# A change to a kernel

A Trainium2 kernel in Tile for eight cores. Each change is traced through the code before it is run; then its result is given, and at the end why.

## The inputs

From the reference program:

~~~python
D_MODEL = 1024
BATCH = 1
SEQ = 256
DEPTH = 1
MOBA_HEADS = 8
MOBA_HEAD_DIM = 64
MOBA_BLOCK = 256
MOBA_TOPK = 3
MOBA_Q_CHUNK = 64
RG_WIDTH = D_MODEL
RG_BLOCKS = 16
RG_BLOCK_DIM = RG_WIDTH // RG_BLOCKS
RG_CONV = 4
RG_C = 8.0
RG_A_MIN = 0.9
RG_A_MAX = 0.999
DIFF_HEADS = 4
DIFF_HEAD_DIM = 64
DIFF_Q_BLOCK = 128
D_FF = 2816
FFN_CONV = 3
N_BRANCHES = 3
RMS_EPS = 1e-6
MOBA_WIDTH = MOBA_HEADS * MOBA_HEAD_DIM
DIFF_QK_WIDTH = DIFF_HEADS * 2 * DIFF_HEAD_DIM
DIFF_V_WIDTH = DIFF_HEADS * 2 * DIFF_HEAD_DIM
IN_WIDTHS = (MOBA_WIDTH, MOBA_WIDTH, MOBA_WIDTH, DIFF_QK_WIDTH, DIFF_QK_WIDTH, DIFF_V_WIDTH, RG_WIDTH, RG_WIDTH, N_BRANCHES * D_MODEL)
IN_COLS = sum(IN_WIDTHS)
kernel_name = 'hybrid_moba_rglru_diffattn_convffn'
_first_inputs = setup_float32
_narrow_inputs = setup_float32
~~~

## The kernel

This version passes the check below.

~~~python
import numpy as np
from concourse import mybir
import concourse.bass as bass
from concourse.replica_groups import get_cc_xor_peer_info
bf = mybir.dt.bfloat16
f32 = mybir.dt.float32
f32r = mybir.dt.float32r
ALU = mybir.AluOpType
AF = mybir.ActivationFunctionType
W8 = ("core_a", "core_b", "hbm")
GROUPS = [list(range(8))]
EPS = 1e-6
NEG = -1.0e30
LNEXP = "natural_log_exp_and_others"
GELU = "gelu_apprx_tanh_and_others"
def input_shard_spec():
    return {
        "rg_conv_w": (None, None, W8),
        "rg_conv_b": (None, W8),
        "rg_b_a": (None, W8),
        "rg_b_x": (None, W8),
        "rg_lambda": (None, W8),
        "rg_w_a": (None, W8, None, None),
        "rg_w_x": (None, W8, None, None),
        "w_branch_a": (None, None, W8),
        "w_branch_b": (None, None, W8),
        "w_branch_c": (None, None, W8),
        "w_out": (None, None, W8),
        "ffn_down": (None, W8, None),
    }
def kernel(tc, ins, outs):
    nc = tc.nc
    slopes = np.zeros((8, 128, 4), np.float32)
    for r in range(8):
        slopes[r, :, 0] = 2.0 ** -(r + 1)
        slopes[r, :, 1] = 2.0 ** (-2.0 * (r // 2 + 1))
        slopes[r, :, 2] = 1 - r % 2
        slopes[r, :, 3] = -(r % 2)
    t_slopes = nc.inline_tensor(slopes, name="c_slopes")
    gsum = np.kron(np.full((8, 8), 1.0 / 1024, np.float32), np.eye(16, dtype=np.float32))
    t_gsum = nc.inline_tensor(gsum, name="c_gsum")
    with tc.sbuf_pool(name="sb", bufs=1) as pool, tc.psum_pool(name="ps", bufs=1) as pp:
        with tc.manual_schedule():
            _body(tc, ins, outs[0], pool, pp, t_slopes, t_gsum)
def _body(tc, ins, out, pool, pp, t_slopes, t_gsum):
    nc = tc.nc
    V, A, P, T, S = nc.vector, nc.scalar, nc.gpsimd, nc.tensor, nc.sync
    cnt = [0]
    def sbt(shape, dt=f32, name=None):
        cnt[0] += 1
        return pool.tile(shape, dt, name=name or f"t{cnt[0]}")
    def ps(shape=(128, 512), dt=f32, tag="mm", bufs=4):
        cnt[0] += 1
        return pp.tile(list(shape), dt, name=f"p{cnt[0]}", tag=tag, bufs=bufs)
    def pq(shape=(128, 512), dt=f32):
        return ps(shape, dt, tag="pd")
    xt = sbt([128, 2, 1024], bf)
    xv = ins["x"][0].rearrange("(t p) d -> p t d", p=128)
    gmix = sbt([128, 8], bf)
    S.dma_start(out=xt[:, 0, :], in_=xv[:, 0, :])
    A.dma_start(out=gmix[:], in_=ins["norm_mix_g"][0].rearrange("(p k) -> p k", k=8))
    A.dma_start(out=xt[:, 1, :], in_=xv[:, 1, :])
    A.preload_act_table_set(LNEXP)
    pid = S.partition_id()
    head = S.snap(pid // 2)
    win = ins["w_in"][0].rearrange("(p k) n -> p k n", k=8)
    w_qk = sbt([128, 8, 128], bf)
    w_dqk = sbt([128, 8, 128], bf)
    w_v = sbt([128, 8, 192], bf)
    w_rx = sbt([128, 8, 128], bf)
    w_rg = sbt([128, 8, 128], bf)
    w_g = sbt([128, 3, 8, 128], bf)
    slp = sbt([128, 4], f32)
    vb = sbt([128, 8], bf)
    vb2 = sbt([128, 9], bf)
    wab = sbt([128, 2, 64], bf)
    xs = sbt([128, 2, 128], bf)
    fc = sbt([4, 704], bf)
    cw, cb = ins["ffn_conv_w"][0], ins["ffn_conv_b"]
    S.dma_start(out=w_rx[:], in_=win[:, :, bass.ds(pid * 128 + 3072, 128)])
    S.dma_start(out=wab[:, 0], in_=ins["rg_w_a"][0].rearrange("b p c -> (b p) c"))
    S.dma_start(out=wab[:, 1], in_=ins["rg_w_x"][0].rearrange("b p c -> (b p) c"))
    S.dma_start(out=w_dqk[:, :, 0:64], in_=win[:, :, bass.ds(pid * 64 + 1536, 64)])
    S.dma_start(out=w_dqk[:, :, 64:128], in_=win[:, :, bass.ds(pid * 64 + 2048, 64)])
    S.dma_start(out=w_qk[:, :, 0:64], in_=win[:, :, bass.ds(pid * 64, 64)])
    S.dma_start(out=w_qk[:, :, 64:128], in_=win[:, :, bass.ds(pid * 64 + 512, 64)])
    lqs = ("diff_lq1", "diff_lk1", "diff_lq2", "diff_lk2")
    def lq_load(i):
        S.dma_start(out=vb2[0:64, 4 + i:5 + i], in_=ins[lqs[i]].rearrange("o c -> c o"))
    S.dma_start(out=w_v[:, :, 0:64], in_=win[:, :, bass.ds(pid * 64 + 1024, 64)])
    S.dma_start(out=slp[:], in_=t_slopes[bass.ds(pid, 1), :, :].rearrange("o p c -> (o p) c"))
    lq_load(0)
    S.dma_start(out=w_v[:, :, 64:192], in_=win[:, :, bass.ds(head * 128 + 2560, 128)])
    for i in (1, 2, 3):
        lq_load(i)
    S.dma_start(out=w_rg[:], in_=win[:, :, bass.ds(pid * 128 + 4096, 128)])
    S.dma_start(out=vb2[:, 3:4], in_=ins["diff_subln_g"].rearrange("o c -> c o"))
    for i in range(3):
        S.dma_start(out=w_g[:, i], in_=win[:, :, bass.ds(pid * 128 + 5120 + i * 1024, 128)])
    S.dma_start(out=vb2[:, 0:3], in_=ins["b_gate"][0].rearrange("(i c) -> c i", i=3)[bass.ds(pid * 128, 128), :])
    w_ba = sbt([128, 4, 128], bf)
    S.dma_start(out=w_ba[:], in_=ins["w_branch_a"][0].rearrange("(p k) n -> p k n", k=4))
    w_bc = sbt([128, 4, 128], bf)
    S.dma_start(out=w_bc[:], in_=ins["w_branch_c"][0].rearrange("(h p) n -> p h n", p=128))
    w_bb = sbt([128, 8, 128], bf)
    S.dma_start(out=w_bb[:], in_=ins["w_branch_b"][0].rearrange("(p k) n -> p k n", k=8))
    blocks = [(0, 128), (128, 128), (256, 96), (352, 128), (480, 128), (608, 96)]
    w_o = sbt([128, 8, 128], bf)
    w_up = sbt([128, 8, 704], bf)
    upv = ins["ffn_up"][0].rearrange("(p k) n -> p k n", k=8)
    w_d = sbt([128, 3, 1024], bf)
    gs = sbt([128, 128], f32)
    gfin = sbt([128, 128], bf)
    zw = sbt([128, 512], bf)
    V.memset(zw[:], 0.0)
    epst = sbt([128, 1], f32)
    V.memset(epst[:], EPS)
    neghalf = sbt([128, 1], f32)
    V.memset(neghalf[:], -0.5)
    onesf = sbt([128, 128], f32)
    V.memset(onesf[:], 1.0)
    onesm = sbt([128, 1], bf)
    V.memset(onesm[:], 1.0 / 1024)
    onesd = sbt([128, 128], bf)
    V.memset(onesd[:], 1.0 / 128)
    rxp = sbt([128, 259], bf)
    V.memset(rxp[:, 0:3], 0.0)
    up = sbt([128, 6, 258], bf)
    V.memset(up[:, :, 0:2], 0.0)
    vpid = V.partition_id()
    vhalf = V.snap(vpid % 2)
    ident = sbt([128, 128], f32)
    P.memset(ident[:], 0.0)
    P.affine_select(out=ident[:], in_=ident[:], pattern=[[-1, 128]], compare_op=ALU.not_equal, fill=1.0, base=0, channel_multiplier=1)
    identb = sbt([128, 128], bf)
    P.tensor_copy(identb[:], ident[:])
    P.dma_start(out=vb[:, 7:8], in_=ins["rg_lambda"].rearrange("o c -> c o"))
    P.dma_start(out=vb[:, 0:4], in_=ins["rg_conv_w"][0].rearrange("j c -> c j"))
    P.dma_start(out=vb[:, 4:5], in_=ins["rg_conv_b"].rearrange("o c -> c o"))
    P.dma_start(out=vb[:, 5:6], in_=ins["rg_b_a"].rearrange("o c -> c o"))
    P.dma_start(out=vb[:, 6:7], in_=ins["rg_b_x"].rearrange("o c -> c o"))
    strip = sbt([128, 384], bf)
    P.iota(strip[:], [[1, 384]], base=-128, channel_multiplier=-1, allow_small_or_imprecise_dtypes=True)
    P.affine_select(out=strip[:], in_=strip[:], pattern=[[-1, 384]], compare_op=ALU.is_ge, fill=NEG, base=128, channel_multiplier=1)
    vc = sbt([128, 8], f32)
    sp = sbt([128, 7], f32)
    nb = sbt([128, 2], f32)
    P.tensor_scalar(sp[:, 1:2], vb[:, 7:8], 0.0, -2.0, ALU.max, ALU.mult)
    P.tensor_tensor(sp[:, 1:2], sp[:, 1:2], vb[:, 7:8], ALU.add)
    P.tensor_scalar(sp[:, 0:1], vb[:, 7:8], -1.0, 0.0, ALU.mult, ALU.max)
    wbd = sbt([128, 2, 128], bf)
    P.memset(wbd[:], 0.0)
    ppid = P.partition_id()
    sid = sbt([128, 2, 128], bf)
    E = sbt([128, 1024], bf)
    r_qk = sbt([128, 8, 128], f32r)
    r_dqk = sbt([128, 8, 128], f32r)
    hr = sbt([128, 8, 256], f32r)
    hb = sbt([128, 8, 256], bf)
    ya_all = sbt([128, 4, 256], bf)
    yb_all = sbt([128, 8, 256], bf)
    yc_all = sbt([128, 8, 128], bf)
    m_all = [sbt([128, 8, 128], bf) for _ in range(2)]
    x_all = [sbt([128, 8, 128], bf) for _ in range(2)]
    q_all = sbt([8, 256], f32r)
    ones8 = sbt([8, 128], f32r)
    V.tensor_copy(ones8[:], onesf[0:8, :])
    red = [sbt([128, 8, 128], bf) for _ in range(2)]
    f_all = [sbt([128, 8, 128], bf) for _ in range(2)]
    part = [sbt([128, 1024], bf) for _ in range(2)]
    o_in = sbt([128, 128], f32)
    with tc.collective(
        replica_groups=GROUPS,
        shared_outs=[ya_all[:], yb_all[:], yc_all[:], q_all[:], o_in[:]] + [t[:] for t in m_all + x_all + f_all + red],
        sems=13,
    ) as cc:
        P.tensor_copy(r_dqk[:], w_dqk[:])
        P.tensor_copy(vc[:, 4:5], vb[:, 4:5])
        P.tensor_scalar(nb[:], vb[:, 5:7], -1.0, None, ALU.mult)
        for b in range(2):
            P.tensor_copy(wbd[b * 64:(b + 1) * 64, :, b * 64:(b + 1) * 64], wab[b * 64:(b + 1) * 64])
        for i in (1, 0):
            P.tensor_scalar(sid[:, i], identb[:], slp[:, i:i + 1], None, ALU.mult)
        lpr = sbt([64, 2], f32)
        P.tensor_tensor(lpr[:, 0:1], vb2[0:64, 4:5], vb2[0:64, 5:6], ALU.mult)
        P.tensor_tensor(lpr[:, 1:2], vb2[0:64, 6:7], vb2[0:64, 7:8], ALU.mult)
        def warm(n, cols=512):
            for _ in range(n):
                w = ps()
                T.matmul(w[:, 0:cols], lhsT=zw[:, 0:128], rhs=zw[:, 0:cols], start=True, stop=True)
        warm(5)
        junk = sbt([128, 2, 1024], bf)
        ssq = sbt([128, 2], f32)
        A.activation(junk[:, 0], xt[:, 0], AF.Square, accum_out=ssq[:, 0:1])
        A.activation(junk[:, 1], xt[:, 1], AF.Square, accum_out=ssq[:, 1:2])
        xtv = xt[:].rearrange("s t (p k) -> s t k p", k=8)
        rst = sbt([128, 2], f32)
        A.activation(rst[:], ssq[:], AF.Ln, bias=epst[:], scale=1.0 / 1024)
        A.activation(rst[:], rst[:], AF.Exp, scale=-0.5)
        for t in range(2):
            for h in range(2):
                tp = pq((128, 4, 128), bf)
                for k in range(4):
                    T.transpose(tp[:, k, :], xtv[:, t, 4 * h + k, :], identb[:])
                ks = slice(4 * h, 4 * h + 4)
                V.tensor_tensor(hr[:, ks, t * 128:(t + 1) * 128], tp[:],
                                gmix[:, ks].unsqueeze(2).to_broadcast([128, 4, 128]), ALU.mult)
        warm(2)
        dr = sbt([128, 2, 128], f32)
        for t in range(2):
            A.activation(dr[:, t], ident[:], AF.Copy, scale=rst[:, t:t + 1])
        V.tensor_copy(hb[:, 0:5], hr[:, 0:5])
        A.copy(hb[:, 5:8], hr[:, 5:8])
        def proj(w, h):
            p = ps()
            for k in range(8):
                T.matmul(p[:, 0:256], lhsT=w[:, k, :], rhs=h[:, k, :], start=(k == 0), stop=(k == 7))
            return p
        dg = sbt([128, 4, 128], bf)
        V.tensor_tensor(dg[:], identb[:].unsqueeze(1).to_broadcast([128, 4, 128]),
                        vb[:, 0:4].unsqueeze(2).to_broadcast([128, 4, 128]), ALU.mult)
        p_rb = ps()
        for t in range(2):
            T.matmul(p_rb[:, t * 128:(t + 1) * 128], lhsT=onesf[:], rhs=dr[:, t], start=True, stop=True)
        rb = sbt([128, 256], f32)
        V.tensor_copy(rb[:], p_rb[:, 0:256])
        A.activation(sp[:, 1:2], sp[:, 1:2], AF.Exp)
        A.activation(sp[:, 3:4], sp[:, 1:2], AF.Ln, bias=1.0)
        p_rx = proj(w_rx, hb)
        V.tensor_tensor(rxp[:, 3:259], p_rx[:, 0:256], rb[:], ALU.mult)
        p_xr = pq()
        for j in range(4):
            T.matmul(p_xr[:, 0:256], lhsT=dg[:, j], rhs=rxp[:, j:j + 256], start=(j == 0), stop=(j == 3))
        xr = sbt([128, 256], bf)
        A.activation(xr[:], p_xr[:, 0:256], AF.Identity, bias=vc[:, 4:5])
        def part_proj(p, w, h, ks):
            for k in ks:
                T.matmul(p[:, 0:256], lhsT=w[:, k, :], rhs=h[:, k, :], start=(k == 0), stop=(k == 7))
        p_dqk = ps()
        p_ri = ps()
        part_proj(p_dqk, r_dqk, hr, range(6))
        T.matmul(p_ri[:, 0:256], lhsT=wbd[:, 0], rhs=xr[:], start=True, stop=True)
        T.matmul(p_ri[:, 256:512], lhsT=wbd[:, 1], rhs=xr[:], start=True, stop=True)
        part_proj(p_dqk, r_dqk, hr, range(6, 8))
        ri = sbt([128, 512], f32)
        A.activation(ri[:, 0:256], p_ri[:, 0:256], AF.Exp, bias=nb[:, 0:1], scale=-1.0)
        A.activation(ri[:, 256:512], p_ri[:, 256:512], AF.Exp, bias=nb[:, 1:2], scale=-1.0)
        V.tensor_scalar(sp[:, 2:3], sp[:, 1:2], 1.0, -1.0, ALU.add, ALU.add)
        V.tensor_tensor(sp[:, 2:3], sp[:, 1:2], sp[:, 2:3], ALU.subtract)
        V.tensor_tensor(sp[:, 3:4], sp[:, 2:3], sp[:, 3:4], ALU.add)
        V.tensor_tensor(sp[:, 3:4], sp[:, 0:1], sp[:, 3:4], ALU.add)
        V.tensor_scalar(sp[:, 4:5], sp[:, 3:4], -8.0, None, ALU.mult)
        V.tensor_copy(r_qk[:], w_qk[:])
        V.tensor_scalar(ri[:], ri[:], 1.0e38, 1.0, ALU.min, ALU.add)
        A.activation(ri[:], ri[:], AF.Ln)
        A.activation(ri[:], ri[:], AF.Exp, scale=-1.0)
        def qk_evac(p):
            q = sbt([64, 256], f32r)
            k = sbt([64, 256], f32r)
            V.scalar_tensor_tensor(q[:], p[0:64, 0:256], 0.125, rb[0:64, :], ALU.mult, ALU.mult)
            V.tensor_tensor(k[:], p[64:128, 0:256], rb[64:128, :], ALU.mult)
            return q, k
        def scores(q, k, i):
            s0, s1 = pq(), pq()
            T.matmul(s0[:, 0:128], lhsT=sid[:, i], rhs=strip[:, 128:256], start=True, stop=False)
            T.matmul(s0[:, 0:128], lhsT=q[:, 0:128], rhs=k[:, 0:128], start=False, stop=True)
            T.matmul(s1[:, 0:256], lhsT=sid[:, i], rhs=strip[:, 0:256], start=True, stop=False)
            T.matmul(s1[:, 0:256], lhsT=q[:, 128:256], rhs=k[:], start=False, stop=True)
            return s0, s1
        dqT, dkT = qk_evac(p_dqk)
        p_qk = ps()
        part_proj(p_qk, r_qk, hr, range(4))
        dps = scores(dqT, dkT, 1)
        part_proj(p_qk, r_qk, hr, range(4, 8))
        def sm_max(p):
            nm = sbt([128, 1], f32)
            V.tensor_reduce(nm[:], p, mybir.AxisListType.X, ALU.max, negate=True)
            return nm
        def sm_exp(p, nm, n, l):
            e = sbt([128, n], bf)
            A.activation(e[:], p, AF.Exp, bias=nm[:], accum_out=l)
            return e
        nm2 = sm_max(dps[0][:, 0:128])
        nm3 = sm_max(dps[1][:, 0:256])
        aa = sbt([128, 256], f32)
        A.activation(aa[:], ri[:, 0:256], AF.Exp, scale=sp[:, 4:5])
        ld = sbt([128, 2], f32)
        d0 = sm_exp(dps[0][:, 0:128], nm2, 128, ld[:, 0:1])
        d1 = sm_exp(dps[1][:, 0:256], nm3, 256, ld[:, 1:2])
        ix = sbt([128, 256], f32)
        P.tensor_tensor(ix[:], ri[:, 256:512], xr[:], ALU.mult)
        for i in range(2):
            P.dma_start(out=fc[0:3, i * 352:(i + 1) * 352], in_=cw[:, bass.ds(ppid * 352 + i * 2816, 352)])
            P.dma_start(out=fc[3:4, i * 352:(i + 1) * 352], in_=cb[:, bass.ds(ppid * 352 + i * 2816, 352)])
        qT, kT = qk_evac(p_qk)
        pvs = []
        def values(t):
            p = ps()
            for k in range(8):
                T.matmul(p[:, 0:192], lhsT=hb[:, k, t * 128:(t + 1) * 128], rhs=w_v[:, k, :], start=(k == 0), stop=(k == 7))
            pvs.append(p)
        values(0)
        v0 = sbt([128, 192], bf)
        v1 = sbt([128, 192], bf)
        v_sb = [v0, v1]
        p_l = ps()
        T.matmul(p_l[:, 0:2], lhsT=onesf[0:64, :], rhs=lpr[:], start=True, stop=True)
        le = sbt([128, 2], f32)
        A.activation(le[:], p_l[:, 0:2], AF.Exp)
        def probs_t(e0, e1):
            p = pq((128, 3, 128), bf)
            T.transpose(p[:, 0], e0[:], identb[:])
            T.transpose(p[:, 1], e1[:, 0:128], identb[:])
            T.transpose(p[:, 2], e1[:, 128:256], identb[:])
            t = sbt([128, 3, 128], bf)
            V.tensor_copy(t[:], p[:])
            return t
        dpt = probs_t(d0, d1)
        A.activation(v0[:], pvs[0][:, 0:192], AF.Copy, scale=rst[:, 0:1])
        aps = scores(qT, kT, 0)
        values(1)
        lam = sbt([128, 1], f32)
        V.scalar_tensor_tensor(lam[:], le[:, 0:1], 0.2, le[:, 1:2], ALU.add, ALU.subtract)
        V.tensor_scalar(lam[:], lam[:], slp[:, 3:4], slp[:, 2:3], ALU.mult, ALU.add)
        rld = sbt([128, 2], f32)
        V.reciprocal(rld[:], ld[:])
        V.tensor_scalar(rld[:], rld[:], lam[:], None, ALU.mult)
        nm0 = sm_max(aps[0][:, 0:128])
        nm1 = sm_max(aps[1][:, 0:256])
        V.tensor_scalar(v1[:], pvs[1][:, 0:192], rst[:, 1:2], None, ALU.mult)
        a2 = sbt([128, 256], f32)
        V.scalar_tensor_tensor(a2[:], aa[:], -1.0, aa[:], ALU.mult, ALU.mult)
        V.tensor_scalar(a2[:], a2[:], 1.0, 1.0e-30, ALU.add, ALU.max)
        lm = sbt([128, 2], f32)
        e0 = sm_exp(aps[0][:, 0:128], nm0, 128, lm[:, 0:1])
        e1 = sm_exp(aps[1][:, 0:256], nm1, 256, lm[:, 1:2])
        A.activation(a2[:], a2[:], AF.Ln)
        A.activation(a2[:], a2[:], AF.Exp, scale=0.5)
        p_o = pq((128, 2, 128))
        T.matmul(p_o[:, 0], lhsT=dpt[:, 0], rhs=v0[:, 64:192], start=True, stop=True)
        T.matmul(p_o[:, 1], lhsT=dpt[:, 1], rhs=v0[:, 64:192], start=True, stop=False)
        T.matmul(p_o[:, 1], lhsT=dpt[:, 2], rhs=v1[:, 64:192], start=False, stop=True)
        o_out = sbt([128, 2, 128], f32)
        for t in range(2):
            A.activation(o_out[:, t], p_o[:, t], AF.Copy, scale=rld[:, t:t + 1])
        A.preload_act_table_set(GELU)
        bb = sbt([128, 256], f32)
        P.tensor_tensor(bb[:], a2[:], ix[:], ALU.mult)
        for arm in tc.SwitchCoreId([mybir.EngineType.Pool], n=128):
            to = get_cc_xor_peer_info(arm.logical, 1)
            cc.remote_dma(o_in[:], o_out[:, 1 - arm.logical % 2, :], remote_sem=cc.sems[12], pid=to.peer_pid,
                          routing_id=to.peer_routing_id, dma_engine_mask=to.peer_dma_mask)
        cc.wait_inc(cc.sems[12], 16, acquire=[o_in[:]])
        p_rg = proj(w_rg, hb)
        rl = sbt([128, 2], f32)
        V.reciprocal(rl[:], lm[:])
        V.tensor_scalar(e0[:], e0[:], rl[:, 0:1], None, ALU.mult)
        V.tensor_scalar(e1[:], e1[:], rl[:, 1:2], None, ALU.mult)
        pt = probs_t(e0, e1)
        p_ya = ps()
        T.matmul(p_ya[0:64, 0:128], lhsT=v0[:, 0:64], rhs=pt[:, 0], start=True, stop=True)
        T.matmul(p_ya[0:64, 128:256], lhsT=v0[:, 0:64], rhs=pt[:, 1], start=True, stop=False)
        T.matmul(p_ya[0:64, 128:256], lhsT=v1[:, 0:64], rhs=pt[:, 2], start=False, stop=True)
        ya = sbt([64, 256], bf)
        A.copy(ya[:], p_ya[0:64, 0:256])
        def gate_mm(i):
            p = ps()
            for k in range(8):
                T.matmul(p[:, 0:256], lhsT=w_g[:, i, k, :], rhs=hb[:, k, :], start=(k == 0), stop=(k == 7))
            return p
        oj = sbt([128, 128], f32)
        oj2 = sbt([128, 128], f32)
        oss = sbt([128, 1], f32)
        ors = sbt([128, 1], f32)
        g8 = sbt([128, 1], f32)
        rgn = sbt([128, 256], f32)
        V.tensor_tensor(rgn[:], p_rg[:, 0:256], rb[:], ALU.mult)
        gl = sbt([128, 256], f32)
        A.activation(gl[:], rgn[:], AF.Gelu_apprx_tanh)
        hh = sbt([128, 256], f32)
        V.tensor_tensor_scan(hh[:], aa[:], bb[:], 0.0, ALU.mult, ALU.add)
        tg = sbt([128, 3, 256], f32)
        V.tensor_tensor(oj[:], o_out[:, bass.ds(vhalf, 1), :].rearrange("p o f -> p (o f)"), o_in[:], ALU.add)
        A.activation(oj2[:], oj[:], AF.Square, accum_out=oss[:])
        P.tensor_scalar(oss[:], oss[:], 1.0 / 128, EPS, ALU.mult, ALU.add)
        P.tensor_tensor(ors[:], oss[:], neghalf[:], ALU.pow)
        V.tensor_scalar(g8[:], vb2[:, 3:4], 0.8, None, ALU.mult)
        pg0 = gate_mm(0)
        pg1 = gate_mm(1)
        yb = sbt([128, 256], bf)
        V.tensor_tensor(yb[:], hh[:], gl[:], ALU.mult)
        on = sbt([128, 128], bf)
        V.tensor_scalar(on[:], oj[:], ors[:], None, ALU.mult)
        otp = pq((128, 128), bf)
        T.transpose(otp[:], on[:], identb[:])
        pg2 = gate_mm(2)
        yc = sbt([128, 128], bf)
        V.tensor_scalar(yc[:], otp[:], g8[:], None, ALU.mult)
        sm = cc.sems
        def send(i, dst, src, k=None):
            if k:
                cc.remote_dma_broadcast_einops(dst[:], src[:], remote_sem=sm[i], repeat="R (p k) f -> S (R p) k f", sizes={"k": k})
            else:
                cc.remote_dma_broadcast_einops(dst[:], src[:], remote_sem=sm[i], repeat="R p f -> S p R f")
        def recv(i, dst):
            cc.wait_inc(sm[i], 16, acquire=[dst[:]])
        send(0, ya_all, ya, 4)
        send(2, yb_all, yb, 8)
        send(1, yc_all, yc)
        P.memset(E[:], 0.0)
        P.tensor_copy(E[:, bass.ds(ppid * 128, 128)], ident[:])
        def after(t, src):
            V.tensor_copy(t, src)
        def up_load(g, kk):
            S.dma_start(out=w_up[:, kk * 4:kk * 4 + 4, g * 352:(g + 1) * 352],
                        in_=upv[:, kk * 4:kk * 4 + 4, bass.ds(pid * 352 + g * 2816, 352)])
        after(xs[0:1, 0:1, 0:1], yc[0:1, 0:1].unsqueeze(1))
        S.dma_start(out=xs[:], in_=xv[:, :, bass.ds(pid * 128, 128)])
        S.dma_start(out=vb2[:, 8:9], in_=ins["norm_ffn_g"].rearrange("o c -> c o")[bass.ds(pid * 128, 128), :])
        S.dma_start(out=w_o[:], in_=ins["w_out"][0].rearrange("(p k) n -> p k n", k=8))
        up_load(0, 0)
        hbg = sbt([128, 4], f32)
        V.tensor_scalar(hbg[:, 0:3], vb2[:, 0:3], 0.5, None, ALU.mult)
        for i, p in ((0, pg0), (1, pg1), (2, pg2)):
            V.tensor_tensor(tg[:, i], p[:, 0:256], rb[:], ALU.mult)
            A.activation(tg[:, i], tg[:, i], AF.Tanh, bias=hbg[:, i:i + 1], scale=0.5)
        A.preload_act_table_set(LNEXP)
        recv(0, ya_all)
        za = pq()
        for k in range(4):
            T.matmul(za[:, 0:256], lhsT=w_ba[:, k], rhs=ya_all[:, k], start=(k == 0), stop=(k == 3))
        ma = sbt([128, 256], f32)
        V.scalar_tensor_tensor(ma[:], tg[:, 0], 1.0, za[:, 0:256], ALU.add, ALU.mult)
        recv(2, yb_all)
        halves = [slice(0, 128), slice(128, 256)]
        zb = [ps(), ps()]
        for t in range(2):
            for k in range(8):
                T.matmul(zb[t][:, 0:128], lhsT=w_bb[:, k], rhs=yb_all[:, k, halves[t]], start=(k == 0), stop=(k == 7))
        recv(1, yc_all)
        ycv = yc_all[:].rearrange("p (h b) f -> p h b f", b=2)
        zc = [pq(), pq()]
        for t in range(2):
            for r in range(4):
                T.matmul(zc[t][:, 0:128], lhsT=w_bc[:, r], rhs=ycv[:, r, t], start=(r == 0), stop=(r == 3))
        mb = sbt([128, 256], f32)
        mc = sbt([128, 256], f32)
        mms = [sbt([128, 128], bf) for _ in range(2)]
        A_, B_ = halves
        def mulz(dst, i, z, t):
            V.scalar_tensor_tensor(dst[:, halves[t]], tg[:, i, halves[t]], 1.0, z[t][:, 0:128], ALU.add, ALU.mult)
        mabs = [sbt([128, 128], f32) for _ in range(2)]
        for t in range(2):
            mulz(mb, 1, zb, t)
            P.tensor_tensor(mabs[t][:], ma[:, halves[t]], mb[:, halves[t]], ALU.add)
        mulz(mc, 2, zc, 0)
        V.tensor_tensor(mms[0][:], mabs[0][:], mc[:, A_], ALU.add)
        mulz(mc, 2, zc, 1)
        send(3, m_all[0], mms[0], 8)
        V.tensor_tensor(mms[1][:], mabs[1][:], mc[:, B_], ALU.add)
        send(4, m_all[1], mms[1], 8)
        after(w_up[0:1, 4:5, 0:1], mms[1][0:1, 0:1].unsqueeze(1))
        up_load(0, 1)
        V.tensor_scalar(hbg[:, 3:4], vb2[:, 8:9], 0.5, None, ALU.mult)
        g2 = sbt([128, 1], f32)
        V.tensor_copy(g2[:], vb2[:, 8:9])
        xsT = sbt([128, 256], f32)
        xsg = sbt([128, 256], f32)
        xtp = pq((128, 256), bf)
        for t in range(2):
            T.transpose(xtp[:, t * 128:(t + 1) * 128], xs[:, t], identb[:])
        A.copy(xsT[:], xtp[:])
        A.activation(xsg[:], xsT[:], AF.Copy, scale=g2[:])
        fvp = ps((128, 6, 4), bf)
        for i, (o, n) in enumerate(blocks):
            T.transpose(fvp[0:n, i, :], fc[:, o:o + n], identb[0:4, 0:4])
        fv = sbt([128, 6, 4], f32)
        V.memset(fv[:], 0.0)
        fvb = fvp[:].rearrange("p (g i) c -> p g i c", g=2)
        fvs = fv[:].rearrange("p (g i) c -> p g i c", g=2)
        V.tensor_copy(fvs[:, :, 0:2], fvb[:, :, 0:2])
        V.tensor_copy(fvs[0:96, :, 2], fvb[0:96, :, 2])
        sq = sbt([128, 256], bf)
        x1 = sbt([128, 256], bf)
        for t in range(2):
            recv(3 + t, m_all[t])
            px = ps()
            for k in range(8):
                T.matmul(px[:, 0:128], lhsT=w_o[:, k], rhs=m_all[t][:, k], start=(k == 0), stop=(k == 7))
            xg = sbt([128, 128], bf)
            V.scalar_tensor_tensor(xg[:], px[:, 0:128], hbg[:, 3:4], xsg[:, halves[t]], ALU.mult, ALU.add)
            send(5 + t, x_all[t], xg, 8)
            V.scalar_tensor_tensor(x1[:, halves[t]], px[:, 0:128], 0.5, xsT[:, halves[t]], ALU.mult, ALU.add)
            A.activation(sq[:, halves[t]], x1[:, halves[t]], AF.Square)
        after(w_up[0:1, 0:1, 352:353], x1[0:1, 255:256].unsqueeze(1))
        up_load(1, 0)
        pds = [pq() for _ in range(4)]
        psst = ps()
        parts = [(0, 0, 512, pds[0][:], A), (0, 512, 512, pds[1][:], V),
                 (1, 512, 512, pds[2][:], V), (1, 0, 256, pds[3][:, 0:256], A), (1, 256, 256, psst[:, 256:512], A)]
        def resid(ps_):
            for t, c, n, p, _ in ps_:
                T.matmul(p, lhsT=x1[:, halves[t]], rhs=E[:, c:c + n], start=True, stop=False)
        resid(parts[0:3])
        pq1 = ps()
        T.matmul(pq1[0:1, 0:256], lhsT=onesm[:], rhs=sq[:], start=True, stop=True)
        resid(parts[3:4])
        qrow = sbt([1, 256], f32r)
        V.tensor_copy(qrow[:], pq1[0:1, 0:256])
        after(w_up[0:1, 4:5, 352:353], sq[0:1, 255:256].unsqueeze(1))
        up_load(1, 1)
        cc.remote_dma_broadcast_einops(q_all[:], qrow[:], remote_sem=sm[7], repeat="R p f -> S (R p) f")
        S.dma_start(out=w_d[:, 0:2, :], in_=ins["ffn_down"][0, 0:256, :].rearrange("(i p) n -> p i n", p=128))
        S.dma_start(out=w_d[0:96, 2, :], in_=ins["ffn_down"][0, 256:352, :])
        S.dma_start(out=gs[:], in_=t_gsum[:, :])
        S.dma_start(out=gfin[:], in_=ins["final_norm_g"][:].rearrange("(c f) -> c f", c=8).unsqueeze(1).to_broadcast([8, 16, 128]))
        fd = sbt([128, 3, 3, 128], bf)
        for i in range(3):
            for j in range(3):
                V.tensor_scalar(fd[:, i, j], identb[:], fv[:, 3 + i, j:j + 1], None, ALU.mult)
        rbf = sbt([128, 256], f32)
        def upmm(ii, pu, ts=(0, 1)):
            o, n = blocks[ii]
            for t in ts:
                for k in range(8):
                    T.matmul(pu[0:n, halves[t]], lhsT=w_up[:, k, o:o + n], rhs=x_all[t][:, k], start=(k == 0), stop=(k == 7))
        def evac(ii, pu):
            n = blocks[ii][1]
            V.tensor_tensor(up[0:n, ii, 2:258], pu[0:n, 0:256], rbf[0:n, :], ALU.mult)
        pgs = [ps(), ps(), ps()]
        pug = [p[:, 0:256] for p in pgs]
        pss = psst[:, 0:256]
        recv(5, x_all[0])
        for i in range(3):
            upmm(i, pug[i], (0,))
        recv(7, q_all)
        T.matmul(pss, lhsT=ones8[:], rhs=q_all[:], start=True, stop=True)
        A.activation(rbf[:], pss, AF.Ln, bias=epst[:])
        A.activation(rbf[:], rbf[:], AF.Exp, scale=-0.5)
        A.preload_act_table_set(GELU)
        recv(6, x_all[1])
        for i in range(3):
            upmm(i, pug[i], (1,))
        puv = []
        for i in range(3):
            pu = ps()
            upmm(3 + i, pu)
            puv.append(pu)
        tt = [sbt([128, 256], f32) for _ in range(3)]
        uu = [sbt([128, 256], f32) for _ in range(3)]
        gg = [sbt([128, 256], bf) for _ in range(3)]
        def g1(i):
            n = blocks[i][1]
            V.tensor_scalar(tt[i][0:n], up[0:n, i, 0:256], fv[0:n, i, 0:1], None, ALU.mult)
        def g2c(i):
            n = blocks[i][1]
            V.scalar_tensor_tensor(uu[i][0:n], up[0:n, i, 1:257], fv[0:n, i, 1:2], tt[i][0:n], ALU.mult, ALU.add)
        t3 = sbt([128, 256], f32)
        def taps(i):
            n = blocks[i][1]
            for j, d in ((0, tt[i]), (1, uu[i]), (2, t3)):
                A.activation(d[0:n], up[0:n, i, j:j + 256], AF.Copy, scale=fv[0:n, i, j:j + 1])
            P.tensor_tensor(tt[i][0:n], tt[i][0:n], uu[i][0:n], ALU.add)
            P.tensor_tensor(tt[i][0:n], tt[i][0:n], t3[0:n], ALU.add)
        def gl(i):
            n = blocks[i][1]
            A.activation(gg[i][0:n], tt[i][0:n], AF.Gelu_apprx_tanh, bias=fv[0:n, i, 3:4])
        def g3(i):
            n = blocks[i][1]
            V.scalar_tensor_tensor(tt[i][0:n], up[0:n, i, 2:258], fv[0:n, i, 2:3], uu[i][0:n], ALU.mult, ALU.add)
            A.activation(gg[i][0:n], tt[i][0:n], AF.Gelu_apprx_tanh, bias=fv[0:n, i, 3:4])
        def g1a(i):
            n = blocks[i][1]
            A.activation(tt[i][0:n], up[0:n, i, 0:256], AF.Copy, scale=fv[0:n, i, 0:1])
        evac(0, pug[0])
        evac(1, pug[1])
        g1(0)
        evac(2, pug[2])
        g1a(1)
        taps(2)
        g2c(0)
        evac(3, puv[0])
        g3(0)
        g2c(1)
        evac(4, puv[1])
        g3(1)
        gl(2)
        evac(5, puv[2])
        act = []
        def conv(i):
            n = blocks[i][1]
            pc = ps()
            for j in range(3):
                T.matmul(pc[0:n, 0:256], lhsT=fd[0:n, i, j, 0:n], rhs=up[0:n, 3 + i, j:j + 256], start=(j == 0), stop=(j == 2))
            return pc
        def glu(i, pc):
            n = blocks[i][1]
            av = sbt([128, 256], bf)
            V.scalar_tensor_tensor(av[0:n], pc[0:n, 0:256], fv[0:n, 3 + i, 3:4], gg[i][0:n], ALU.add, ALU.mult)
            act.append(av)
        pcs = [conv(i) for i in range(3)]
        for i in range(3):
            glu(i, pcs[i])
        def down(j, i):
            t, c, m, p, _ = parts[j]
            n = blocks[i][1]
            T.matmul(p, lhsT=act[i][0:n, halves[t]], rhs=w_d[0:n, i, c:c + m], start=False, stop=(i == 2))
        def out_part(j):
            t, c, m, p, eng = parts[j]
            if eng is A:
                A.copy(part[t][:, c:c + m], p)
            else:
                V.tensor_copy(part[t][:, c:c + m], p)
        def scatter(t):
            cc.remote_dma_broadcast_einops(
                red[t][:], part[t][:], remote_sem=sm[8 + t], rearrange="R (S q) (c f) -> S (c q) R f", sizes={"c": 8})
        for i in range(3):
            down(0, i)
            down(1, i)
        out_part(0)
        A.preload_act_table_set("sqrt_and_others")
        out_part(1)
        scatter(0)
        for j in (2, 3, 4):
            if j == 4:
                resid(parts[4:])
            for i in range(3):
                down(j, i)
            out_part(j)
        scatter(1)
        gsr = sbt([128, 128], f32r)
        V.tensor_copy(gsr[:], gs[:])
        warm(2)
        fss = [sbt([128, 1], f32r) for _ in range(2)]
        frs = [sbt([128, 1], f32) for _ in range(2)]
        fj = sbt([128, 128], f32)
        fos = [sbt([128, 128], bf) for _ in range(2)]
        prs = [ps(), ps()]
        pfs = [ps(), ps()]
        def sums(t, rs):
            for r in rs:
                T.matmul(prs[t][:, 0:128], lhsT=identb[:], rhs=red[t][:, r], start=(r == 0), stop=(r == 7))
        def squares(t):
            with nc.allow_low_precision(reason="accumulates in float32, stored as the float32r matmul operand"):
                A.activation(fj[:], prs[t][:, 0:128], AF.Square, accum_out=fss[t][:, 0:1])
        def finish(t):
            A.activation(frs[t][:], pfs[t][:, 0:1], AF.Sqrt, bias=epst[:])
            V.reciprocal(frs[t][:], frs[t][:])
            V.scalar_tensor_tensor(fos[t][:], prs[t][:, 0:128], frs[t][:], gfin[:], ALU.mult, ALU.mult)
        def total(t):
            T.matmul(pfs[t][:, 0:1], lhsT=gsr[:], rhs=fss[t][:], start=True, stop=True)
        cc.wait_inc(sm[8], 16, acquire=[red[0][:]])
        sums(0, range(8))
        squares(0)
        cc.wait_inc(sm[9], 16, acquire=[red[1][:]])
        sums(1, range(5))
        total(0)
        sums(1, range(5, 8))
        finish(0)
        squares(1)
        total(1)
        finish(1)
        for arm in tc.SwitchCoreId([mybir.EngineType.Pool, mybir.EngineType.SP], n=128):
            r = arm.logical % 8
            to = get_cc_xor_peer_info(arm.logical, r)
            masks = [get_cc_xor_peer_info(arm.logical - r + q, q).peer_dma_mask for q in range(8)]
            arrivals = sum(bin(m).count("1") for m in masks)
            for t in range(2):
                pieces = [([bass.Src(fos[t][c * 16:(c + 1) * 16, :])],
                           [bass.Dst(f_all[t][r * 16:(r + 1) * 16, c, :], rid=to.peer_routing_id, pnc=to.peer_pid, write_sem=sm[10 + t].sem)])
                          for c in range(8)]
                cc.remote_dma_fused([bass.RemoteDMATransfer(dma_engine_mask=to.peer_dma_mask, pieces=pieces)])
            if r == 0:
                for t in range(2):
                    cc.wait_inc(sm[10 + t], arrivals, acquire=[f_all[t][:]])
                    S.dma_start(out=out[0, t * 128:(t + 1) * 128, :], in_=f_all[t][:].rearrange("p c f -> p (c f)"))
~~~

## The check

Each version is built for the chip and then run in the instruction-level simulator with its race detector on. The run must end, and the outputs must be finite and agree with the reference within bounds. A version can fail by a data race, a semaphore race, a deadlock, NaN or inf, wrong values, a read of memory that it has not written, or a refusal by the build. The simulator fills memory that was never written with NaN and refuses most reads of bytes that still belong to an earlier tile. Tile gives a tile its slot at its first write; tiles of one tag take their slots in the order in which the code first writes them, while other ready work may be reordered; a deadlock over slots is found when the kernel is built.

## Change 1, to the kernel above

~~~diff
--- before.py
+++ after.py
@@ -104,6 +104,9 @@
     S.dma_start(out=w_bc[:], in_=ins["w_branch_c"][0].rearrange("(h p) n -> p h n", p=128))
     w_bb = sbt([128, 8, 128], bf)
     S.dma_start(out=w_bb[:], in_=ins["w_branch_b"][0].rearrange("(p k) n -> p k n", k=8))
+    for i in range(2):
+        S.dma_start(out=fc[0:3, i * 352:(i + 1) * 352], in_=cw[:, bass.ds(pid * 352 + i * 2816, 352)])
+        S.dma_start(out=fc[3:4, i * 352:(i + 1) * 352], in_=cb[:, bass.ds(pid * 352 + i * 2816, 352)])
     blocks = [(0, 128), (128, 128), (256, 96), (352, 128), (480, 128), (608, 96)]
     w_o = sbt([128, 8, 128], bf)
     w_up = sbt([128, 8, 704], bf)
@@ -179,11 +182,6 @@
         P.tensor_scalar(nb[:], vb[:, 5:7], -1.0, None, ALU.mult)
         for b in range(2):
             P.tensor_copy(wbd[b * 64:(b + 1) * 64, :, b * 64:(b + 1) * 64], wab[b * 64:(b + 1) * 64])
-        for i in (1, 0):
-            P.tensor_scalar(sid[:, i], identb[:], slp[:, i:i + 1], None, ALU.mult)
-        lpr = sbt([64, 2], f32)
-        P.tensor_tensor(lpr[:, 0:1], vb2[0:64, 4:5], vb2[0:64, 5:6], ALU.mult)
-        P.tensor_tensor(lpr[:, 1:2], vb2[0:64, 6:7], vb2[0:64, 7:8], ALU.mult)
         def warm(n, cols=512):
             for _ in range(n):
                 w = ps()
@@ -245,15 +243,17 @@
         ri = sbt([128, 512], f32)
         A.activation(ri[:, 0:256], p_ri[:, 0:256], AF.Exp, bias=nb[:, 0:1], scale=-1.0)
         A.activation(ri[:, 256:512], p_ri[:, 256:512], AF.Exp, bias=nb[:, 1:2], scale=-1.0)
-        V.tensor_scalar(sp[:, 2:3], sp[:, 1:2], 1.0, -1.0, ALU.add, ALU.add)
-        V.tensor_tensor(sp[:, 2:3], sp[:, 1:2], sp[:, 2:3], ALU.subtract)
-        V.tensor_tensor(sp[:, 3:4], sp[:, 2:3], sp[:, 3:4], ALU.add)
-        V.tensor_tensor(sp[:, 3:4], sp[:, 0:1], sp[:, 3:4], ALU.add)
-        V.tensor_scalar(sp[:, 4:5], sp[:, 3:4], -8.0, None, ALU.mult)
+        P.tensor_scalar(sp[:, 2:3], sp[:, 1:2], 1.0, -1.0, ALU.add, ALU.add)
+        P.tensor_tensor(sp[:, 2:3], sp[:, 1:2], sp[:, 2:3], ALU.subtract)
+        P.tensor_tensor(sp[:, 3:4], sp[:, 2:3], sp[:, 3:4], ALU.add)
+        P.tensor_tensor(sp[:, 3:4], sp[:, 0:1], sp[:, 3:4], ALU.add)
+        P.tensor_scalar(sp[:, 4:5], sp[:, 3:4], -8.0, None, ALU.mult)
+        for i in (1, 0):
+            P.tensor_scalar(sid[:, i], identb[:], slp[:, i:i + 1], None, ALU.mult)
+        lpr = sbt([64, 2], f32)
+        P.tensor_tensor(lpr[:, 0:1], vb2[0:64, 4:5], vb2[0:64, 5:6], ALU.mult)
+        P.tensor_tensor(lpr[:, 1:2], vb2[0:64, 6:7], vb2[0:64, 7:8], ALU.mult)
         V.tensor_copy(r_qk[:], w_qk[:])
-        V.tensor_scalar(ri[:], ri[:], 1.0e38, 1.0, ALU.min, ALU.add)
-        A.activation(ri[:], ri[:], AF.Ln)
-        A.activation(ri[:], ri[:], AF.Exp, scale=-1.0)
         def qk_evac(p):
             q = sbt([64, 256], f32r)
             k = sbt([64, 256], f32r)
@@ -263,138 +263,147 @@
         def scores(q, k, i):
             s0, s1 = pq(), pq()
             T.matmul(s0[:, 0:128], lhsT=sid[:, i], rhs=strip[:, 128:256], start=True, stop=False)
+            T.matmul(s1[:, 0:256], lhsT=sid[:, i], rhs=strip[:, 0:256], start=True, stop=False)
             T.matmul(s0[:, 0:128], lhsT=q[:, 0:128], rhs=k[:, 0:128], start=False, stop=True)
-            T.matmul(s1[:, 0:256], lhsT=sid[:, i], rhs=strip[:, 0:256], start=True, stop=False)
             T.matmul(s1[:, 0:256], lhsT=q[:, 128:256], rhs=k[:], start=False, stop=True)
             return s0, s1
-        dqT, dkT = qk_evac(p_dqk)
-        p_qk = ps()
-        part_proj(p_qk, r_qk, hr, range(4))
-        dps = scores(dqT, dkT, 1)
-        part_proj(p_qk, r_qk, hr, range(4, 8))
-        def sm_max(p):
-            nm = sbt([128, 1], f32)
-            V.tensor_reduce(nm[:], p, mybir.AxisListType.X, ALU.max, negate=True)
-            return nm
-        def sm_exp(p, nm, n, l):
-            e = sbt([128, n], bf)
-            A.activation(e[:], p, AF.Exp, bias=nm[:], accum_out=l)
-            return e
-        nm2 = sm_max(dps[0][:, 0:128])
-        nm3 = sm_max(dps[1][:, 0:256])
-        aa = sbt([128, 256], f32)
-        A.activation(aa[:], ri[:, 0:256], AF.Exp, scale=sp[:, 4:5])
-        ld = sbt([128, 2], f32)
-        d0 = sm_exp(dps[0][:, 0:128], nm2, 128, ld[:, 0:1])
-        d1 = sm_exp(dps[1][:, 0:256], nm3, 256, ld[:, 1:2])
-        ix = sbt([128, 256], f32)
-        P.tensor_tensor(ix[:], ri[:, 256:512], xr[:], ALU.mult)
-        for i in range(2):
-            P.dma_start(out=fc[0:3, i * 352:(i + 1) * 352], in_=cw[:, bass.ds(ppid * 352 + i * 2816, 352)])
-            P.dma_start(out=fc[3:4, i * 352:(i + 1) * 352], in_=cb[:, bass.ds(ppid * 352 + i * 2816, 352)])
-        qT, kT = qk_evac(p_qk)
-        pvs = []
-        def values(t):
-            p = ps()
-            for k in range(8):
-                T.matmul(p[:, 0:192], lhsT=hb[:, k, t * 128:(t + 1) * 128], rhs=w_v[:, k, :], start=(k == 0), stop=(k == 7))
-            pvs.append(p)
-        values(0)
-        v0 = sbt([128, 192], bf)
-        v1 = sbt([128, 192], bf)
-        v_sb = [v0, v1]
-        p_l = ps()
-        T.matmul(p_l[:, 0:2], lhsT=onesf[0:64, :], rhs=lpr[:], start=True, stop=True)
-        le = sbt([128, 2], f32)
-        A.activation(le[:], p_l[:, 0:2], AF.Exp)
-        def probs_t(e0, e1):
+        def sm_max(s_):
+            out_ = []
+            for p, n in zip(s_, (128, 256)):
+                nm = sbt([128, 1], f32)
+                V.tensor_reduce(nm[:], p[:, 0:n], mybir.AxisListType.X, ALU.max, negate=True)
+                out_.append(nm)
+            return out_
+        def sm_exp(s_, nm, l):
+            es = []
+            for t, n in enumerate((128, 256)):
+                e = sbt([128, n], bf)
+                A.activation(e[:], s_[t][:, 0:n], AF.Exp, bias=nm[t][:], accum_out=l[:, t:t + 1])
+                es.append(e)
+            return es
+        def probs_tp(e):
             p = pq((128, 3, 128), bf)
-            T.transpose(p[:, 0], e0[:], identb[:])
-            T.transpose(p[:, 1], e1[:, 0:128], identb[:])
-            T.transpose(p[:, 2], e1[:, 128:256], identb[:])
+            T.transpose(p[:, 0], e[0][:], identb[:])
+            T.transpose(p[:, 1], e[1][:, 0:128], identb[:])
+            T.transpose(p[:, 2], e[1][:, 128:256], identb[:])
+            return p
+        def probs_evac(p):
             t = sbt([128, 3, 128], bf)
             V.tensor_copy(t[:], p[:])
             return t
-        dpt = probs_t(d0, d1)
-        A.activation(v0[:], pvs[0][:, 0:192], AF.Copy, scale=rst[:, 0:1])
-        aps = scores(qT, kT, 0)
-        values(1)
+        def values(p, t, ks):
+            for k in ks:
+                T.matmul(p[:, 0:192], lhsT=hb[:, k, t * 128:(t + 1) * 128], rhs=w_v[:, k, :], start=(k == 0), stop=(k == 7))
+        v0 = sbt([128, 192], bf)
+        v1 = sbt([128, 192], bf)
+        aa = sbt([128, 256], f32)
+        a2 = sbt([128, 256], f32)
+        bb = sbt([128, 256], f32)
+        ix = sbt([128, 256], f32)
+        le = sbt([128, 2], f32)
         lam = sbt([128, 1], f32)
-        V.scalar_tensor_tensor(lam[:], le[:, 0:1], 0.2, le[:, 1:2], ALU.add, ALU.subtract)
-        V.tensor_scalar(lam[:], lam[:], slp[:, 3:4], slp[:, 2:3], ALU.mult, ALU.add)
+        ld = sbt([128, 2], f32)
+        lm = sbt([128, 2], f32)
         rld = sbt([128, 2], f32)
-        V.reciprocal(rld[:], ld[:])
-        V.tensor_scalar(rld[:], rld[:], lam[:], None, ALU.mult)
-        nm0 = sm_max(aps[0][:, 0:128])
-        nm1 = sm_max(aps[1][:, 0:256])
-        V.tensor_scalar(v1[:], pvs[1][:, 0:192], rst[:, 1:2], None, ALU.mult)
-        a2 = sbt([128, 256], f32)
+        rl = sbt([128, 2], f32)
+        o_out = sbt([128, 2, 128], f32)
+        rgn = sbt([128, 256], f32)
+        gl = sbt([128, 256], f32)
+        hh = sbt([128, 256], f32)
+        ya = sbt([64, 256], bf)
+        yb = sbt([128, 256], bf)
+        yc = sbt([128, 128], bf)
+        oj = sbt([128, 128], f32)
+        oj2 = sbt([128, 128], f32)
+        on = sbt([128, 128], bf)
+        oss = sbt([128, 1], f32)
+        ors = sbt([128, 1], f32)
+        g8 = sbt([128, 1], f32)
+        tg = sbt([128, 3, 256], f32)
+        dqT, dkT = qk_evac(p_dqk)
+        p_qk = proj(r_qk, hr)
+        dps = scores(dqT, dkT, 1)
+        V.tensor_scalar(ri[:], ri[:], 1.0e38, 1.0, ALU.min, ALU.add)
+        A.activation(ri[:], ri[:], AF.Ln)
+        A.activation(ri[:, 0:256], ri[:, 0:256], AF.Exp, scale=-1.0)
+        A.activation(aa[:], ri[:, 0:256], AF.Exp, scale=sp[:, 4:5])
+        qT, kT = qk_evac(p_qk)
+        nmd = sm_max(dps)
+        p_l = ps()
+        T.matmul(p_l[:, 0:2], lhsT=onesf[0:64, :], rhs=lpr[:], start=True, stop=True)
+        pv0 = ps()
+        values(pv0, 0, range(8))
+        d = sm_exp(dps, nmd, ld)
+        A.activation(le[:], p_l[:, 0:2], AF.Exp)
+        A.activation(ri[:, 256:512], ri[:, 256:512], AF.Exp, scale=-1.0)
+        P.tensor_tensor(ix[:], ri[:, 256:512], xr[:], ALU.mult)
         V.scalar_tensor_tensor(a2[:], aa[:], -1.0, aa[:], ALU.mult, ALU.mult)
         V.tensor_scalar(a2[:], a2[:], 1.0, 1.0e-30, ALU.add, ALU.max)
-        lm = sbt([128, 2], f32)
-        e0 = sm_exp(aps[0][:, 0:128], nm0, 128, lm[:, 0:1])
-        e1 = sm_exp(aps[1][:, 0:256], nm1, 256, lm[:, 1:2])
+        A.activation(v0[:], pv0[:, 0:192], AF.Copy, scale=rst[:, 0:1])
+        aps = scores(qT, kT, 0)
+        nmm = sm_max(aps)
+        pv1 = ps()
+        values(pv1, 1, range(4))
+        dtp = probs_tp(d)
+        values(pv1, 1, range(4, 8))
         A.activation(a2[:], a2[:], AF.Ln)
         A.activation(a2[:], a2[:], AF.Exp, scale=0.5)
+        e = sm_exp(aps, nmm, lm)
+        A.preload_act_table_set(GELU)
+        dpt = probs_evac(dtp)
+        P.tensor_tensor(bb[:], a2[:], ix[:], ALU.mult)
+        V.tensor_scalar(v1[:], pv1[:, 0:192], rst[:, 1:2], None, ALU.mult)
+        V.scalar_tensor_tensor(lam[:], le[:, 0:1], 0.2, le[:, 1:2], ALU.add, ALU.subtract)
+        V.reciprocal(rld[:], ld[:])
+        V.tensor_scalar(lam[:], lam[:], slp[:, 3:4], slp[:, 2:3], ALU.mult, ALU.add)
+        V.tensor_scalar(rld[:], rld[:], lam[:], None, ALU.mult)
+        p_rg = ps()
+        part_proj(p_rg, w_rg, hb, range(6))
         p_o = pq((128, 2, 128))
         T.matmul(p_o[:, 0], lhsT=dpt[:, 0], rhs=v0[:, 64:192], start=True, stop=True)
         T.matmul(p_o[:, 1], lhsT=dpt[:, 1], rhs=v0[:, 64:192], start=True, stop=False)
         T.matmul(p_o[:, 1], lhsT=dpt[:, 2], rhs=v1[:, 64:192], start=False, stop=True)
-        o_out = sbt([128, 2, 128], f32)
-        for t in range(2):
-            A.activation(o_out[:, t], p_o[:, t], AF.Copy, scale=rld[:, t:t + 1])
-        A.preload_act_table_set(GELU)
-        bb = sbt([128, 256], f32)
-        P.tensor_tensor(bb[:], a2[:], ix[:], ALU.mult)
+        part_proj(p_rg, w_rg, hb, range(6, 8))
+        for t in range(2):
+            V.tensor_scalar(o_out[:, t], p_o[:, t], rld[:, t:t + 1], None, ALU.mult)
         for arm in tc.SwitchCoreId([mybir.EngineType.Pool], n=128):
             to = get_cc_xor_peer_info(arm.logical, 1)
             cc.remote_dma(o_in[:], o_out[:, 1 - arm.logical % 2, :], remote_sem=cc.sems[12], pid=to.peer_pid,
                           routing_id=to.peer_routing_id, dma_engine_mask=to.peer_dma_mask)
         cc.wait_inc(cc.sems[12], 16, acquire=[o_in[:]])
-        p_rg = proj(w_rg, hb)
-        rl = sbt([128, 2], f32)
+        V.tensor_tensor(rgn[:], p_rg[:, 0:256], rb[:], ALU.mult)
         V.reciprocal(rl[:], lm[:])
-        V.tensor_scalar(e0[:], e0[:], rl[:, 0:1], None, ALU.mult)
-        V.tensor_scalar(e1[:], e1[:], rl[:, 1:2], None, ALU.mult)
-        pt = probs_t(e0, e1)
+        for t in range(2):
+            V.tensor_scalar(e[t][:], e[t][:], rl[:, t:t + 1], None, ALU.mult)
+        def gate_mm(p, i, ks):
+            for k in ks:
+                T.matmul(p[:, 0:256], lhsT=w_g[:, i, k, :], rhs=hb[:, k, :], start=(k == 0), stop=(k == 7))
+        pg0, pg1 = ps(), ps()
+        gate_mm(pg0, 0, range(6))
+        etp = probs_tp(e)
+        gate_mm(pg0, 0, range(6, 8))
+        V.tensor_tensor_scan(hh[:], aa[:], bb[:], 0.0, ALU.mult, ALU.add)
+        pt = probs_evac(etp)
+        gate_mm(pg1, 1, range(2))
         p_ya = ps()
         T.matmul(p_ya[0:64, 0:128], lhsT=v0[:, 0:64], rhs=pt[:, 0], start=True, stop=True)
         T.matmul(p_ya[0:64, 128:256], lhsT=v0[:, 0:64], rhs=pt[:, 1], start=True, stop=False)
         T.matmul(p_ya[0:64, 128:256], lhsT=v1[:, 0:64], rhs=pt[:, 2], start=False, stop=True)
-        ya = sbt([64, 256], bf)
+        gate_mm(pg1, 1, range(2, 8))
+        A.activation(gl[:], rgn[:], AF.Gelu_apprx_tanh)
         A.copy(ya[:], p_ya[0:64, 0:256])
-        def gate_mm(i):
-            p = ps()
-            for k in range(8):
-                T.matmul(p[:, 0:256], lhsT=w_g[:, i, k, :], rhs=hb[:, k, :], start=(k == 0), stop=(k == 7))
-            return p
-        oj = sbt([128, 128], f32)
-        oj2 = sbt([128, 128], f32)
-        oss = sbt([128, 1], f32)
-        ors = sbt([128, 1], f32)
-        g8 = sbt([128, 1], f32)
-        rgn = sbt([128, 256], f32)
-        V.tensor_tensor(rgn[:], p_rg[:, 0:256], rb[:], ALU.mult)
-        gl = sbt([128, 256], f32)
-        A.activation(gl[:], rgn[:], AF.Gelu_apprx_tanh)
-        hh = sbt([128, 256], f32)
-        V.tensor_tensor_scan(hh[:], aa[:], bb[:], 0.0, ALU.mult, ALU.add)
-        tg = sbt([128, 3, 256], f32)
+        V.tensor_tensor(yb[:], hh[:], gl[:], ALU.mult)
+        V.tensor_scalar(g8[:], vb2[:, 3:4], 0.8, None, ALU.mult)
         V.tensor_tensor(oj[:], o_out[:, bass.ds(vhalf, 1), :].rearrange("p o f -> p (o f)"), o_in[:], ALU.add)
         A.activation(oj2[:], oj[:], AF.Square, accum_out=oss[:])
         P.tensor_scalar(oss[:], oss[:], 1.0 / 128, EPS, ALU.mult, ALU.add)
         P.tensor_tensor(ors[:], oss[:], neghalf[:], ALU.pow)
-        V.tensor_scalar(g8[:], vb2[:, 3:4], 0.8, None, ALU.mult)
-        pg0 = gate_mm(0)
-        pg1 = gate_mm(1)
-        yb = sbt([128, 256], bf)
-        V.tensor_tensor(yb[:], hh[:], gl[:], ALU.mult)
-        on = sbt([128, 128], bf)
         V.tensor_scalar(on[:], oj[:], ors[:], None, ALU.mult)
+        pg2 = ps()
+        gate_mm(pg2, 2, range(6))
         otp = pq((128, 128), bf)
         T.transpose(otp[:], on[:], identb[:])
-        pg2 = gate_mm(2)
-        yc = sbt([128, 128], bf)
+        gate_mm(pg2, 2, range(6, 8))
         V.tensor_scalar(yc[:], otp[:], g8[:], None, ALU.mult)
         sm = cc.sems
         def send(i, dst, src, k=None):
~~~

### Trace

1. Hunks in the diff's order.
 - (a) Four `fc` loads go from the P queue to S, and the offset uses `pid` in place of `ppid`.
 - (b) `sid` and `lpr` leave the head of P's stream.
 - (c) The five log1p lines on `sp` go from V to P, followed by `sid` and `lpr`. The `ri` min/Ln/Exp block is taken out here.
 - (d) `scores` opens both groups before it closes either. `sm_max`, `sm_exp` and the probs helpers become list-based. SBUF tiles are declared early. The attention section is reordered, with `o_out` moved from A to V and p_rg, pg0, pg1, pg2 and pv1 split around other matmuls. PSUM tags mm and pd keep 4 slots each.

2. (a) Are all names and bytes ready? `cw, cb` and `fc = sbt([4, 704], bf)` stand above the new loop, and `pid = S.partition_id()` belongs to the issuing engine. For i=0 the columns are pid*352..+352. For i=1 they are offset by 2816, so core 7 ends at 2464+2816+352 = 5632 = 2*D_FF, in range. Destinations are fc rows 0:3 and 3:4, columns 0:352 and 352:704: the same bytes as before, each written once. The reader is `T.transpose(fvp[0:n, i, :], fc[:, o:o + n], ...)`, much later. `ppid` is still defined and still used for `E`.

3. Could the S queue refuse these loads? The Trainium skill says a casting DMA needs GpSimd, while HWDGE takes plain copies. The dtype of `ffn_conv_w` in DRAM is not printed. The neighbouring small vectors (`b_gate`, `diff_subln_g`, `norm_ffn_g`) go on S into bf tiles, so nothing printed points to a cast. That dtype stays a small unseen risk.

4. (c) Who writes `sp` before P reads it? sp[:,1:2] comes from `A.activation(sp[:, 1:2], sp[:, 1:2], AF.Exp)`, sp[:,3:4] from the Ln, and sp[:,0:1] from P at the start. All are earlier in the code, and dependencies across engines get waits. P is given only SBUF operands, so its lack of a PSUM port does not matter. The arithmetic is (u+1)-1, u minus that, plus Ln, plus sp0, times -8: the same chain in fp32. The reader `scale=sp[:, 4:5]` in `aa` comes later.

5. Moved `sid`, `lpr`: `sid` is written before `scores(dqT, dkT, 1)`, and `lpr` before the p_l matmul. P at that point waits only for the A Exp/Ln of `sp` and the slp/vb2 loads; none of those needs PE's scores. No cycle.

6. `ri`: A's two exps fill both halves. V then applies min/add over 512 columns, A takes Ln over 512, Exp over 0:256, `aa`, and later Exp over 256:512 before `ix`. Each half is inverted exactly once. Nothing between reads 256:512 in its Ln state.

7. `scores`: does opening s1 clear the bits of s0? s0 and s1 are two pd tiles, each 2 KiB, so two banks; `first_mm` clears one bank only. The second matmul of s0 adds to its own bias term. Closed by `s0, s1 = pq(), pq()`.

8. The pd slots, by first write: tp0..3, p_xr, dps0, dps1, aps0, aps1, dtp, p_o, etp, otp, za.
 - p_xr follows tp0, dps0 follows tp1, dps1 follows tp2, and aps0 follows tp3; the tp's are read by V into hr early.
 - aps1 follows p_xr, read by A into `xr`.
 - dtp follows dps0 and p_o follows dps1. Both are released by V's `nmd` and A's `d`; dtp needs `d` anyway.
 - etp follows aps0 and otp follows aps1, released by `nmm` and `e`.
 - za follows dtp, released by `dpt`.
 No release needs a PE instruction behind the waiting one.

9. The mm slots: p_rb, p_rx, p_dqk, p_ri, p_qk, p_l, pv0, pv1, p_rg, pg0, pg1, p_ya, pg2.
 - p_qk waits for `rb`, p_l for `rxp`, pv0 for `qk_evac(p_dqk)`, and pv1 for A's two exps of p_ri.
 - p_rg waits for `qk_evac(p_qk)`, pg0 for A's `le`, pg1 for `v0`, and p_ya for `v1`.
 - pg2 waits for `rgn`. V's `rgn` needs p_rg, finished on PE before pg0 starts, and the V work ahead of it (`o_out`) needs p_o, also earlier on PE.
 The pair `pg0, pg1 = ps(), ps()` is first written in that order too. Afterwards zb0 takes p_ya's slot, released by the `ya` copy; zb1 takes pg0's, fvp pg1's and the first px pg2's, released by the tg products. Those readers come ahead.

10. Cross-engine order for a hang.
 - V: dqk evac, min/add, qk evac, nmd, a2, nmm, dpt, v1, lam/rld, o_out, rgn, rl, e scaling, scan, pt, yb, g8, oj, on, yc.
 - PE: p_qk, dps, p_l, pv0, aps, pv1 first half, dtp, pv1 rest, p_rg 0..5, p_o, p_rg 6..7, pg0 0..5, etp, pg0 rest, pg1 0..1, p_ya, pg1 rest, pg2 0..5, otp, pg2 rest.
 dtp needs A's `d`, which needs `nmd`: earlier. p_o needs dpt and v1, and v1 needs pv1: earlier. etp needs the scaled e, which V reaches after o_out and rgn, both fed by PE work before etp. The scan needs `bb` from P, which needs `a2` and `ix`, not etp. otp needs `on`, then P's `ors`, A's Square, V's `oj` and the peer's o_out; A's preceding `ya` copy needs p_ya, ahead of otp. The chain closes forward.

11. The exchange: P issues `ix`, `bb`, then the Switch, whose source `o_out` is now written by V. The same tile is read by remote_dma, so the dependency follows the writer. sems[12] is still raised once by one peer and waited to 16 with `acquire=[o_in[:]]`. Each core sends before it needs the arrival, so the pair does not block.

12. PSUM accumulation in split groups: p_rg with k 0..5 then 6..7 keeps start at k=0 and stop at k=7 through `part_proj`. pg0 (6+2), pg1 (2+6), pg2 (6+2) and pv1 (4+4) do likewise. The interposed matmuls land in other live tiles, hence other banks. In p_ya, the column 0:128 group is complete before the second start clears bits in the bank.

13. Renamed values: later code does not use `pvs`, `e0`, `d0` or `v_sb`. `d` and `e` are not read after this section except as intended; `d` inside `taps` is local. `ld` and `lm` get both columns through `l[:, t:t + 1]` before the reciprocals. `le` is written before `lam`, and `rld` before `o_out`. The early declarations replace equal ones, so space barely moves.

14. Activation sets: GELU is preloaded after the last `e` Exp. Only Gelu, Copy, Square and Tanh follow until LNEXP. `o_out` on V takes one PSUM tensor with a [128,1] SBUF scalar, which is legal.

15. Weighing: no fault was found. The riskiest new access is remote_dma's read of V-written `o_out` amid the new slot order; it is closed by the `V.tensor_scalar(o_out[:, t], ...)` lines standing before the Switch, with p_o's inputs all earlier. The remaining doubt is the unseen DRAM dtype on S. The forecast is a pass.

Verdict before the run: it passes the check (chance of passing: 86 in 100).

### Result

The version passed the check.

## Why change 1 passed

A near version read memory that it had not written, or went out of bounds:

~~~text
concourse.bass_interp.WorkerFailure: Worker process crashed during simulation: 1 (exit code 1), 2 (exit code 1), 3 (exit code 1), 4 (exit code 1), 5 (exit code 1), 6 (exit code 1), 7 (exit code 1), 8 (exit code 1)
Worker 1 raised RuntimeError: Attempt to read data for sbuf tensor t35_193 (id: 40) accessed memory that's uninitialized
(The other workers' errors are in this exception's `raised`, and on stderr.)
~~~

From that version to this one (the hunks that bear on the fault; 3 others are left out):

~~~diff
--- before.py
+++ after.py
@@ -183,14 +183,4 @@
         for b in range(2):
             P.tensor_copy(wbd[b * 64:(b + 1) * 64, :, b * 64:(b + 1) * 64], wab[b * 64:(b + 1) * 64])
-        P.tensor_scalar(sp[:, 2:3], sp[:, 1:2], 1.0, -1.0, ALU.add, ALU.add)
-        P.tensor_tensor(sp[:, 2:3], sp[:, 1:2], sp[:, 2:3], ALU.subtract)
-        P.tensor_tensor(sp[:, 3:4], sp[:, 2:3], sp[:, 3:4], ALU.add)
-        P.tensor_tensor(sp[:, 3:4], sp[:, 0:1], sp[:, 3:4], ALU.add)
-        P.tensor_scalar(sp[:, 4:5], sp[:, 3:4], -8.0, None, ALU.mult)
-        for i in (1, 0):
-            P.tensor_scalar(sid[:, i], identb[:], slp[:, i:i + 1], None, ALU.mult)
-        lpr = sbt([64, 2], f32)
-        P.tensor_tensor(lpr[:, 0:1], vb2[0:64, 4:5], vb2[0:64, 5:6], ALU.mult)
-        P.tensor_tensor(lpr[:, 1:2], vb2[0:64, 6:7], vb2[0:64, 7:8], ALU.mult)
         def warm(n, cols=512):
             for _ in range(n):
@@ -254,4 +244,14 @@
         A.activation(ri[:, 0:256], p_ri[:, 0:256], AF.Exp, bias=nb[:, 0:1], scale=-1.0)
         A.activation(ri[:, 256:512], p_ri[:, 256:512], AF.Exp, bias=nb[:, 1:2], scale=-1.0)
+        P.tensor_scalar(sp[:, 2:3], sp[:, 1:2], 1.0, -1.0, ALU.add, ALU.add)
+        P.tensor_tensor(sp[:, 2:3], sp[:, 1:2], sp[:, 2:3], ALU.subtract)
+        P.tensor_tensor(sp[:, 3:4], sp[:, 2:3], sp[:, 3:4], ALU.add)
+        P.tensor_tensor(sp[:, 3:4], sp[:, 0:1], sp[:, 3:4], ALU.add)
+        P.tensor_scalar(sp[:, 4:5], sp[:, 3:4], -8.0, None, ALU.mult)
+        for i in (1, 0):
+            P.tensor_scalar(sid[:, i], identb[:], slp[:, i:i + 1], None, ALU.mult)
+        lpr = sbt([64, 2], f32)
+        P.tensor_tensor(lpr[:, 0:1], vb2[0:64, 4:5], vb2[0:64, 5:6], ALU.mult)
+        P.tensor_tensor(lpr[:, 1:2], vb2[0:64, 6:7], vb2[0:64, 7:8], ALU.mult)
         V.tensor_copy(r_qk[:], w_qk[:])
         def qk_evac(p):
~~~

The tile in which the near version broke is `sp`. Column 3 has its first writer in `A.activation(sp[:, 3:4], sp[:, 1:2], AF.Ln, bias=1.0)`. In this version `P.tensor_tensor(sp[:, 3:4], sp[:, 2:3], sp[:, 3:4], ALU.add)` stands after it, so Tile orders the Pool read behind that write.

The near version put the five `sp` lines right after the `wbd` copies, ahead of the Exp and the Ln. Tile derives dependencies in the order in which the code writes the accesses, so no earlier write of column 3 existed to wait for. Columns 0 and 1 already had Pool writers, and column 2 is written by the first of the five lines. The third line is therefore the first to read unwritten bytes.

The message names `t35_193`. Counting `sbt` calls from `xt` as 1 gives `vc` 34 and `sp` 35, so the tile is `sp`; the column is deduced, as the message does not give it. The rule comes from the message and the check: a `tensor_tensor` may not read never-written bytes. Moving the five lines from V to Pool is harmless here: all operands are in SBUF, and the pass shows that Pool takes their ops. The inputs of `sid` and `lpr` had writers above both places. On a chip the near version would likely have used leftover bytes and a pre-Exp column 1: not run.

The trace in hindsight. The forecast was right. Step 4 decided it: it named the writers of `sp` columns 0, 1 and 3 and placed them before the Pool reads; for the Ln into column 3, and for the Exp of column 1, the near version lacked that order. Step 15 chose the `o_out` exchange as the riskiest access, while the recorded near break was in `sp`. Recounted: core 7's `fc` columns end at 2464+2816+352 = 5632. Step 3 rested on an unprinted DRAM dtype; the pass settles that the build and the simulator accept these loads on S. The pass also settles steps 8 to 10 for the checker: no slot deadlock and no hang.

To carry over. When a chain that updates a small tile in place is moved to another engine or earlier in the code, list each column it reads and find that column's first writer above the new position, since Tile orders a read only behind writes that the code has already made.
